# A change to a kernel

A Trainium2 kernel in raw Bass. Each change is traced through the code before it is run; then its result is given, and at the end why.

## The inputs

From the reference program:

~~~python
D_MODEL = 1024
BATCH = 1
SEQ = 256
DEPTH = 2
GRID_W = 64
CTX_LEN = 256
LN_EPS = 1e-5
HEAD_DIM = 64
N_HEADS_A = D_MODEL // (2 * HEAD_DIM)
V_DIM = 2 * HEAD_DIM
QK_W = N_HEADS_A * 2 * HEAD_DIM
V_W = N_HEADS_A * V_DIM
ATTN_OUT = V_W
ATTN_SCALE = HEAD_DIM ** -0.5
Q_BLOCK = 128
ROPE_BASE = 10000.0
ROPE_AXIS_PAIRS = HEAD_DIM // 4
CHUNK = 128
SGU_GROUPS = 4
SGU_W = D_MODEL // 2
SGU_GC = SGU_W // SGU_GROUPS
AB_IN = 2 * QK_W + V_W + 2 * SGU_W
AB_OUT = ATTN_OUT + SGU_W
AB_SPLITS = [QK_W, 2 * QK_W, 2 * QK_W + V_W, 2 * QK_W + V_W + SGU_W]
POOL_WINDOWS = (2, 4, 8, 16)
N_POOL_GROUPS = len(POOL_WINDOWS)
POOL_W = D_MODEL
POOL_GC = POOL_W // N_POOL_GROUPS
P_HEADS = 8
N_KEYS = 128
N_EXPERTS = N_KEYS * N_KEYS
P_TOPK = 16
D_KEY = 256
D_KEY_HALF = D_KEY // 2
PEER_BLOCK = 128
N_MIXERS = 2
N_MOBA = (DEPTH + 1) // 2
N_GDN = DEPTH // 2
MOBA_HEAD_DIM = 128
MOBA_HEADS = D_MODEL // MOBA_HEAD_DIM
MOBA_WIDTH = MOBA_HEADS * MOBA_HEAD_DIM
MOBA_BLOCK = 256
def setup_inputs(seed=0):
    out = dict(first_inputs(seed))
    for name, value in second_inputs(seed + 1).items():
        if name != "x":
            out[name + "_2"] = value
    return out
def setup_inputs(seed=0):
    import zlib
    import numpy as np
    out = dict(_drawn_inputs(seed))
    spreads = {}
    factors = {'ada_b': 2.736,
     'diff_lam': 5.426,
     'diff_norm_g': 7.489,
     'sgu_ln_g': 8.0,
     'sgu_ln_b': 29.767,
     'sgu_b': 7.094,
     'pool_scale': 4.979,
     'ln_g_2': 11.692,
     'ln_b_2': 12.06,
     'gdn_norm_w_2': 49.764}
    for name, (base, spread) in spreads.items():
        noise = np.random.default_rng([zlib.crc32(name.encode()), seed]).standard_normal(out[name].shape)
        drawn = base * np.exp(spread * noise) if base else spread * noise
        out[name] = __import__('jax').numpy.asarray(drawn.astype(out[name].dtype))
    for name, factor in factors.items():
        out[name] = (out[name] * factor).astype(out[name].dtype)
    return out
~~~

## The kernel

This version passes the check below. Parts that the changes do not touch are left out, as marked.

~~~python
import math
import numpy as np
import concourse.bass as bass
from concourse import mybir
F = mybir.dt.float32
U32 = mybir.dt.uint32
ALU = mybir.AluOpType
ACT = mybir.ActivationFunctionType
AX = mybir.AxisListType.X
NEG = -1e30
ALPHA = 4.0 ** 0.25
F16 = mybir.dt.float16
R = mybir.dt.float32r
# ... lines 14 to 74 left out
    at, out = 0, {}
# ... lines 76 to 106 left out
    def up(self):
        self.n += 1
        return self.sem
    def at(self, k):
        assert k > 0
        return self.sem, self.base + k
    def now(self):
        return self.sem, self.n
class Signals(dict):
# ... lines 116 to 122 left out
    def of(self, *names):
        return [self[x] for x in names]
    def here(self, *names):
        for x in names:
            if x not in self:
                self.passing.add(x)
        return [self[x] for x in names]
# ... lines 130 to 135 left out
def build(nc, w, cst_d, prm_d, rows_d, cnd_d, x_d, xT_d, cT_d, sguw_d, lng_d, out_d):
    pe, dve, act, pool, sp = nc.tensor, nc.vector, nc.scalar, nc.gpsimd, nc.sync
    sg = Signals(nc)
# ... lines 139 to 156 left out
    PS = nc.alloc_psum_tensor("PS", [128, 8, 512], F)
# ... lines 158 to 165 left out
        at, n = CONST_AT[name]
        return CP[:, at:at + n]
    ident, ones, iota, iota16 = cp("ident"), cp("ones"), cp("iota"), cp("iota16")
    def prm(name):
        at, n = PRM_AT[name]
        return PR[:, at:at + n]
    def row(name):
        at, n = ROW_AT[name]
# ... lines 174 to 189 left out
    def slot_of(kind, i):
        s = ITEM[kind, i] % RING
        return ring[:, s * 2048:(s + 1) * 2048]
    def loaded(kind, i):
        n = ITEM[kind, i]
        return full[n % RING], 16 * (n // RING + 1)
    def read_of(kind, i):
        return was_read[ITEM[kind, i] % RING]
    def read_done(kind, i):
        n = ITEM[kind, i]
        return was_read[n % RING], n // RING + 1
    def sp_ring():
        for n, (kind, i) in enumerate(STREAM):
            s = n % RING
            src = w[kind][i]
            if n >= RING:
                sp.wait_ge(was_read[s], n // RING)
            sp.dma_start(ring[:, s * 2048:s * 2048 + src.shape[1]], src).then_inc(full[s], 16)
# ... lines 208 to 227 left out
    def projT3(hi, lo, b, HH, HL, out, ready=lambda c: None):
        h3, l3 = (z.rearrange("p (c f) -> p c f", c=8) for z in (hi, lo))
        sl = slice(b * 128, (b + 1) * 128)
        for c in range(8):
            ready(c)
            t = mm3(out, (h3[:, c, sl], l3[:, c, sl]), (HH[:, c, :], HL[:, c, :]), c == 0, c == 7)
        return t
    def projR3(hi, lo, tb, HH, HL, out, ready=lambda c: None):
        h3, l3 = (z.rearrange("p (c f) -> p c f", c=8) for z in (hi, lo))
        sl = slice(tb * 128, (tb + 1) * 128)
# ... lines 238 to 241 left out
    def transpose4(bank, src, k0=0):
        for j in range(4):
            t = pe.transpose(PS[:, bank, j * 128:(j + 1) * 128], src(j), ident)
        return t
    def dve_ada(kind, n, cond, cols):
        wt = slot_of(kind, n)
        dve.wait_ge(*loaded(kind, n))
# ... lines 249 to 252 left out
        t.then_inc(read_of(kind, n), 1)
    def dve_ada_end(kind, n, cols, bias, scales):
        dve.wait_ge(*read_done(kind, n))
# ... lines 256 to 259 left out
    def dve_gate(cols, work):
        diagonal, = sg.of("gate_diagonal")
        dve.tensor_tensor(work.rearrange("p (c m) -> p c m", c=8), ident.unsqueeze(1).to_broadcast([128, 8, 128]),
                          cols.unsqueeze(2).to_broadcast([128, 8, 128]), ALU.mult).then_inc(diagonal.up(), 1)
    def pe_gate(work, banks):
        diagonal, sums = sg.of("gate_diagonal", "gate_sums")
# ... lines 266 to 268 left out
    def act_gate(banks):
        sums, gate = sg.of("gate_sums", "gate")
# ... lines 271 to 273 left out
    def pool_ln(i):
        ln, moved = sg.of("ln_loaded", "ln_done")
        if i:
            pool.wait_ge(*moved.now())
        for j in range(2):
            src = lng_d[2 * i + j:2 * i + j + 1, :].rearrange("a d -> (a d)").partition_broadcast(128)
            pool.dma_start(LN[:, 1024 * j:1024 * j + 1024], src).then_inc(ln.sem, 16)
# ... lines 281 to 283 left out
    def dve_ln(i, y_of, order=TILES, gated=None, mod=None):
        st, mv, rs, nm = ln_parts()
        gate, var, sd, nrm, moved = sg.of("gate", "ln_var", "ln_sd", "ln_shift", "ln_done")
# ... lines 287 to 294 left out
        dve.wait_ge(*(gated or gate.at(1)))
# ... lines 296 to 302 left out
        for k, (tb, nh) in enumerate(order):
            sl = slice(nh * 512, nh * 512 + 512)
            dve.wait_ge(*y_of(k))
            dve.tensor_tensor(tmp[:, tb, sl], PS[:, YB[tb][nh], :], GR[:, sl], ALU.mult).then_inc(d.up(), 1)
            dve.wait_ge(*d.now())
            dve.scalar_tensor_tensor(xs[:, tb, sl], xs[:, tb, sl], ALPHA, tmp[:, tb, sl],
# ... lines 309 to 315 left out
            dve.bn_stats(st[:, o:o + 6], xs[:, tb, sl]).then_inc(d.up(), 1)
# ... lines 317 to 325 left out
    def dve_ln_gain(i, after):
        ln, moved = sg.of("ln_loaded", "ln_done")
        dve.wait_ge(ln.sem, 32 * (i + 1))
        for tb in range(2):
# ... lines 330 to 335 left out
    def act_ln():
        st, mv, rs, nm = ln_parts()
        var, sd, nrm, scale = sg.of("ln_var", "ln_sd", "ln_shift", "ln_scaled")
# ... lines 339 to 349 left out
    def pe_turn():
        scale, turned, part = sg.of("ln_scaled", "x_turned", "turned_part")
        for tb in range(2):
            pe.wait_ge(*scale.at(tb + 1))
            for c in range(8):
                at = c % 2 * 256 + tb * 128
                t = pe.transpose(PS[:, 4 + c // 2, at:at + 128], xs[:, tb, c * 128:(c + 1) * 128], ident)
# ... lines 357 to 361 left out
    def act_hT(i, HH):
        sc, sh = FM[:, 0:8], FM[:, 8:16]
        h_dve, h_hi = sg.of("h_dve", "h_hi")
# ... lines 365 to 371 left out
        def high(q, *ready):
            act.wait_ge(*ready)
            act.copy(HH[:, 2 * q:2 * q + 2, :], hT[:, 2 * q:2 * q + 2, :]).then_inc(h_hi.up(), 1)
        one = scaled(1)
        high(0, *h_dve.at(1))
        high(1, *one)
        three = scaled(3)
        high(2, *h_dve.at(2))
        high(3, *three)
    def dve_hT(i, HH, HL):
        sc, sh = FM[:, 0:8], FM[:, 8:16]
        h_dve, h_hi, h_lo = sg.of("h_dve", "h_hi", "h_lo")
# ... lines 384 to 389 left out
        for q in range(4):
            dve.wait_ge(*h_hi.at(q + 1))
            c = slice(2 * q, 2 * q + 2)
            dve.tensor_tensor(HL[:, c, :], hT[:, c, :], HH[:, c, :].bitcast(F), ALU.subtract).then_inc(h_lo.up(), 1)
# ... lines 394 to 396 left out
    class Parts:
# ... lines 398 to 400 left out
        def of(self, m):
            return self.slots[m % self.n]
    NEXT = ["wq0", "pin", "wq1", "min", "gin"]
    def act_next(i, b, *slot_free):
        split, = sg.of("split")
        act.wait_ge(*loaded(NEXT[i], b))
        act.wait_ge(*slot_free)
        act.copy(HI[:, 2048 * b:2048 * b + 2048], slot_of(NEXT[i], b)).then_inc(split.up(), 1)
    def dve_next(i, b):
        split, = sg.of("split")
        dve.wait_ge(split.sem, 2 * i + b + 1)
        dve.tensor_tensor(LO[:, 2048 * b:2048 * b + 2048], slot_of(NEXT[i], b), HI[:, 2048 * b:2048 * b + 2048].bitcast(F),
                          ALU.subtract).then_inc(read_of(NEXT[i], b), 1)
    def act_hi(parts, kind, i, m, *slot_free):
        hi, = sg.of("hi")
        act.wait_ge(*loaded(kind, i))
        if m >= parts.n:
            act.wait_ge(*slot_free)
        act.copy(parts.of(m)[0], slot_of(kind, i)).then_inc(hi.up(), 1)
    def dve_lo(parts, kind, i, m):
        hi, = sg.of("hi")
        h, l = parts.of(m)
        dve.wait_ge(*hi.at(m + 1 - parts.first))
        dve.tensor_tensor(l, slot_of(kind, i), h.bitcast(F), ALU.subtract).then_inc(read_of(kind, i), 1)
    def pool_lo(parts, kind, i, m):
        hi, = sg.of("hi")
# ... lines 427 to 433 stand in the diff
            hi, lo = parts.of(m0 + n)
# ... lines 435 to 440 stand in the diff
                sl = slice(tb * 128, (tb + 1) * 128)
                o = PS[:, YB[tb][nh], :]
                for c in range(4):
                    kc = kg * 4 + c
                    t = mm3(o, (HH[:, kc, sl], HL[:, kc, sl]), (h3[:, c, :], l3[:, c, :]), kc == 0, kc == 7)
                if kg:
                    t.then_inc(y.up(), 1)
                elif tb:
                    t.then_inc(group.up(), 1)
    def rows3_end(n, groups):
        y, group = sg.of("y_done", "group")
        return y.at(n + 1) if n % 2 else group.at(groups + n // 2 + 1)
    condT = prm("cond").rearrange("p (c z) -> p c z", z=2)
    ar = Arena()
    qT = ar.get("qT", 2048, "p (h t) -> p h t", h=8)
# ... lines 456 to 485 left out
    def pe_start():
        silu, mod_rows, rows_in, mod_cols = sg.here("silu", "mod_rows", "rows_in", "mod_cols")
        def turn(q):
            pe.wait_ge(*rows_in.at(q + 1))
            for o in range(4 * q, 4 * q + 4):
                t = pe.transpose(PS[:, 4, 2 * o:2 * o + 2], rows2[:, 128 * o:128 * o + 128], ident[0:2, 0:2])
            t.then_inc(mod_cols.up(), 1)
        pe.wait_ge(*silu.at(1))
        for n in range(8):
            wt = slot_of("adn", n).rearrange("p (c f) -> p c f", c=8)
            pe.wait_ge(*loaded("adn", n))
            for c in range(8):
                t = mm(PS[0:2, n // 2, n % 2 * 256:n % 2 * 256 + 256], condT[:, c, :], wt[:, c, :], c == 0, c == 7)
            t.then_inc(read_of("adn", n), 1)
# ... lines 500 to 504 left out
    def act_start():
        silu, x_in, x_hi, rows_in = sg.here("silu", "x_in", "x_hi", "rows_in")
        act.wait_ge(fetched["prm"], 16)
        act.activation(prm("cond"), prm("cond"), ACT.Silu).then_inc(silu.up(), 1)
        act.wait_ge(fetched["c"], 16)
        act.activation(CR[:, :], CR[:, :], ACT.Silu).then_inc(silu.up(), 1)
        for q in range(4):
            act.wait_ge(*read_done("adn", 2 * q + 1))
# ... lines 513 to 521 left out
    def dve_start():
# ... lines 523 to 525 left out
        both = PS[:, 4, 0:32].rearrange("p (o z) -> p z o", z=2)
# ... lines 527 to 538 left out
        for q in range(2):
            dve.wait_ge(*x_hi.at(q + 1))
            c = slice(4 * q, 4 * q + 4)
            dve.tensor_tensor(XL[:, c, :], hT[:, c, :], XH[:, c, :].bitcast(F), ALU.subtract).then_inc(x_lo.up(), 1)
    def dve_context():
# ... lines 544 to 549 left out
        dve.tensor_tensor(YL, hcT, YH.bitcast(F), ALU.subtract).then_inc(x_lo.up(), 1)
# ... lines 551 to 566 left out
    def dve_unit_norm():
        lam_sum, evac, var = sg.here("lam_sum", "evac", "unit_var")
# ... lines 569 to 575 left out
        dve.wait_ge(*evac.at(8))
        for tb in range(2):
# ... lines 578 to 588 left out
    def dve_unit_v():
# ... lines 590 to 592 left out
        dve.tensor_tensor(lam[:, 2:3], lam[:, 0:1], lam[:, 1:2], ALU.subtract).then_inc(d.up(), 1)
# ... lines 594 to 599 left out
        for tb in range(2):
            dve.tensor_scalar(gv[:, tb, :], gv[:, tb, :], mv[:, 2 * tb:2 * tb + 1], rs[:, tb:tb + 1],
                              ALU.subtract, ALU.mult).then_inc(d.up(), 1)
# ... lines 603 to 606 left out
    def pe_unit_mix():
        v, mixed = sg.here("unit_v", "unit_mixed")
        pe.wait_ge(fetched["sguw"], 16)
        for tb in range(2):
            pe.wait_ge(*v.at(tb + 1))
            for g4 in range(4):
                sl = slice(g4 * 128, (g4 + 1) * 128)
                t = mm(PS[:, 6 + tb, sl], sguw[:, g4, :], gv[:, tb, sl], True, True)
            t.then_inc(mixed.up(), 1)
    def dve_unit_gate():
        mixed, u = sg.here("unit_mixed", "unit_gated")
        for tb in range(2):
            dve.wait_ge(*mixed.at(tb + 1))
            for g4 in range(4):
                sl = slice(g4 * 128, (g4 + 1) * 128)
                t = dve.scalar_tensor_tensor(gu[:, tb, sl], PS[:, 6 + tb, sl], prm("sgub")[:, g4:g4 + 1],
# ... lines 623 to 626 left out
        for tb in range(2):
# ... lines 628 to 631 left out
        for tb in range(2):
# ... lines 633 to 635 left out
    def dve_unit_lo():
        u_hi, = sg.here("unit_hi")
        for tb in range(2):
            sl = slice(tb * 128, (tb + 1) * 128)
            dve.wait_ge(*u_hi.at(tb + 1))
            dve.tensor_tensor(UL[:, :, sl], PS[:, 6 + tb, :].rearrange("p (g q) -> p g q", g=4),
                              UH[:, :, sl].bitcast(F), ALU.subtract).then_inc(d.up(), 1)
    def pe_ab():
        x_lo, group, evac, rot, sin = sg.here("x_lo", "group", "evac", "rotated", "rope_sin")
        def rotate(r):
            i = AB_OF_ROPE[r]
            pe.wait_ge(*evac.at(i + 1))
# ... lines 648 to 650 left out
        for m, n in enumerate(AB_ORDER):
            hi, lo = ab.of(m)
            pe.wait_ge(*read_done("abin", n))
# ... lines 654 to 657 left out
            for i, z, b, r in ab_of(n):
                H, L = (XH, XL) if z == "x" else (YH, YL)
                if i >= 6:
                    was = AB_GROUPS[i - 6][3]
                    pe.wait_ge(*(evac.at(i - 5) if was is None else sin.at(was + 1)))
# ... lines 663 to 671 left out
    def act_ab():
        group, evac, rot, cos = sg.here("group", "evac", "rotated", "rope_cos")
        def hi(m):
            act_hi(ab, "abin", AB_ORDER[m], m, *(group.at(AB_ENDS[m - 2]) if m >= 2 else ()))
        for m, n in enumerate(AB_ORDER):
# ... lines 677 to 680 left out
            for i, z, b, r in ab_of(n):
                act.wait_ge(*group.at(i + 1))
                src = PS[:, i % 6, 0:256]
                at = n % 4 * 256
                if r is not None:
# ... lines 686 to 688 left out
                    act.copy(raws[r % 2], src).then_inc(evac.up(), 1)
                elif n < 8:
                    act.copy(kT[:, (2 * n + b) % 8, 0:256], src).then_inc(evac.up(), 1)
                elif n < 12:
                    act.copy(va[:, (2 if z == "x" else 0) + b, at:at + 256], src).then_inc(evac.up(), 1)
                else:
                    act.activation(gg[:, b, at:at + 256], src, ACT.Gelu_apprx_tanh).then_inc(evac.up(), 1)
# ... lines 696 to 699 left out
    def dve_ab():
        evac, rot, cos, sin, add = sg.here("evac", "rotated", "rope_cos", "rope_sin", "rope_add")
        def rotate(r):
            i = AB_OF_ROPE[r]
            dst, tm = rope_dst(r), tms[r % 2]
            dve.wait_ge(*evac.at(i + 1))
# ... lines 706 to 766 left out
    UNITS = [(h, qb) for h in range(8) for qb in range(2)]
    NU = len(UNITS)
    def about_hi(m):
        n, (out_hi,) = ABOUT_ORDER[m], sg.here("out_hi")
        act.wait_ge(*loaded("about", n))
        if m >= 2:
            act.wait_ge(*about_end(m - 2))
        act.copy(bo.of(m)[0], slot_of("about", n)).then_inc(out_hi.up(), 1)
    def about_lo(m):
        n, (out_hi,) = ABOUT_ORDER[m], sg.here("out_hi")
        dve.wait_ge(*out_hi.at(m + 1))
        dve.tensor_tensor(bo.of(m)[1], slot_of("about", n), bo.of(m)[0].bitcast(F), ALU.subtract).then_inc(
# ... lines 779 to 782 left out
    def pe_attention():
        s_, e_, comb, tr, at_, o_, oc = sg.here(
            "scores", "exps", "combined", "p_turned", "p_kept", "o_done", "o_kept")
        for step in range(NU + 3):
            u = step
            if u < NU:
                h, qb = UNITS[u]
                for m in range(2):
                    i = 2 * u + m
                    if i >= 4:
                        pe.wait_ge(*e_.at(i - 3))
# ... lines 794 to 796 left out
            if 0 <= u < NU:
# ... lines 798 to 800 left out
                transpose4(4 + u % 2, lambda j: pA[u % 2][:, j * 128:(j + 1) * 128]).then_inc(tr.up(), 1)
            u = step - 3
            if 0 <= u < NU:
                h, qb = UNITS[u]
                pe.wait_ge(*at_.at(u + 1))
                if u >= 2:
                    pe.wait_ge(*oc.at(u - 1))
# ... lines 808 to 810 left out
                t.then_inc(o_.up(), 1)
    def dve_attention():
        s_, mx, e_, comb, o_, oc = sg.here("scores", "maxima", "exps", "combined", "o_done", "o_kept")
        for step in range(NU + 3):
            u = step
            if u < NU:
                s8 = stt[u % 3]
                for m in range(2):
# ... lines 819 to 824 left out
                    dve.tensor_scalar(s8[:, 2 + m:3 + m], s8[:, m:m + 1], -0.125, None, ALU.mult).then_inc(mx.up(), 1)
            u = step - 1
            if 0 <= u < NU:
                s8, P, Am = stt[u % 3], pP[u % 3], pA[u % 2]
                dve.wait_ge(*e_.at(2 * u + 2))
# ... lines 830 to 839 left out
            if 0 <= u < NU:
                h, qb = UNITS[u]
# ... lines 842 to 846 left out
    def act_attention():
        mx, e_, comb, tr, at_, o_, oc, sq = sg.here(
            "maxima", "exps", "combined", "p_turned", "p_kept", "o_done", "o_kept", "o_squares")
        for step in range(NU + 4):
# ... lines 851 to 867 left out
            if 0 <= u < NU:
                h, qb = UNITS[u]
# ... lines 870 to 879 left out
    def dve_head_norm():
        ms, rms, normed, sq, oc = sg.here("o_ms", "o_rms", "o_normed", "o_squares", "o_kept")
# ... lines 882 to 895 left out
    def pe_about():
        normed, tr, kept, y, gate, part, lo, e_ = sg.here(
            "o_normed", "o_turned", "o_in", "y_done", "gate", "part_done", "o_lo", "exps")
        def item(m):
# ... lines 900 to 902 left out
            for tb in range(2):
                sl = slice(tb * 128, (tb + 1) * 128)
# ... lines 905 to 923 left out
    def dve_about():
        y, tr, o_hi, lo = sg.here("y_done", "o_turned", "o_in", "o_lo")
# ... lines 926 to 937 left out
    def act_about():
        ms, rms, tr, kept = sg.here("o_ms", "o_rms", "o_turned", "o_in")
# ... lines 940 to 963 left out
    def peer(layer, gate_cols, next_mod, extra, pool_extra=None, act_extra=None):
        ar = Arena()
        sp_ = Parts(2)
        HH, HL = (ar.get("h_part", 2048, "p (c t) -> p c t", dt=R, c=8) for _ in range(2))
# ... lines 968 to 1160 left out
        def dve_route():
# ... lines 1162 to 1202 left out
            dve.tensor_tensor(e3, b3, b3[:, :, 0:1].to_broadcast([128, 16, 16]), ALU.subtract).then_inc(exps_.up(), 1)
# ... lines 1204 to 1214 left out
            dve.tensor_tensor(gT[:, 1, :], gf, gT[:, 0, :], ALU.subtract).then_inc(g_lo.up(), 1)
# ... lines 1216 to 1284 left out
        def act_v(s, kind, i, b):
            act.wait_ge(*loaded(kind, i))
# ... lines 1287 to 1294 left out
            act.copy(v_at(s)[0], half(kind, i, b)).then_inc(v_hi.up(), 1)
# ... lines 1296 to 1298 left out
        def dve_last_v(m):
# ... lines 1300 to 1303 left out
            if m % 2:
                dve.tensor_tensor(l, half(down_, m // 2, 1), h.bitcast(F), ALU.subtract).then_inc(read_of(down_, m // 2), 1)
            else:
                dve.tensor_tensor(l, half(down_, m // 2, 0), h.bitcast(F), ALU.subtract).then_inc(v_lo.up(), 1)
        def dve_gated(s, between=lambda: None):
# ... lines 1309 to 1318 left out
            dve.tensor_tensor(Cl, Cs[s % 2], Ch.bitcast(F), ALU.subtract).then_inc(c_lo.up(), 1)
# ... lines 1320 to 1324 left out
        def pe_down(s):
# ... lines 1326 to 1328 left out
            if s < N0:
                pe.wait_ge(*read_done(uv, s))
            elif (s - N0) % 2:
                pe.wait_ge(*read_done(down_, (s - N0) // 2))
            else:
                pe.wait_ge(*v_lo.at((s - N0) // 2 + 1))
            for tb in range(2):
                sl = slice(tb * 128, (tb + 1) * 128)
# ... lines 1337 to 1394 left out
        def dve_experts():
# ... lines 1396 to 1406 left out
            def u_lo_of(s):
                h, l = u_at(s + LEAD)
                dve.wait_ge(*u_hi.at(s + LEAD + 1))
                dve.tensor_tensor(l, half(uv, s, 0), h.bitcast(F), ALU.subtract).then_inc(u_lo.up(), 1)
# ... lines 1411 to 1414 left out
            for s in range(128):
                if s < N0:
# ... lines 1417 to 1420 left out
                    dve.tensor_tensor(l, half(uv, s, 1), h.bitcast(F), ALU.subtract).then_inc(read_of(uv, s), 1)
# ... lines 1422 to 1467 left out
    def pool_cond():
        pool.wait_ge(*read_done("ada1", 23))
        pool.dma_start(CR[:, :], cnd_d[2].partition_broadcast(128)).then_inc(fetched["c2"], 16)
    def act_cond():
        act.wait_ge(fetched["c2"], 16)
        act.activation(CR[:, :], CR[:, :], ACT.Silu).then_inc(sg["cond2"].up(), 1)
# ... lines 1474 to 1478 left out
    HH, HL = (ar.get("h_part", 2048, "p (c t) -> p c t", dt=R, c=8) for _ in range(2))
# ... lines 1480 to 1483 left out
    def pe_pool():
        group, evac, mixed, m_in, e_mm, e_in, h_lo, e_lo = sg.here(
            "group", "evac", "mixed", "m_in", "e_done", "e_in", "h_lo", "e_lo")
        gate, = sg.here("gate")
        for n in range(4):
            hi, lo = pl.of(n)
            pe.wait_ge(*read_done("pin", n))
            for tb in range(2):
                projR3(hi, lo, tb, HH, HL, PS[:, 2 * n + tb, 0:256], *([pe_h] if n + tb == 0 else [])).then_inc(group.up(), 1)
        pe.wait_ge(*evac.at(8))
# ... lines 1494 to 1501 left out
        wt = slot_of("pgrp", 0).rearrange("p (g c e) -> p g c e", g=4, c=2)
        pe.wait_ge(*loaded("pgrp", 0))
        pe.wait_ge(*m_in.at(8))
        for c in range(8):
# ... lines 1506 to 1510 left out
            else:
                t.then_inc(read_of("pgrp", 0), 1)
        pe_rows3(pl, "pout", 4, HH, HL, lambda tb: pe.wait_ge(*e_lo.at(4)))
    def act_pool():
        group, evac, mixed, m_in, e_mm, e_in, e_hi = sg.here("group", "evac", "mixed", "m_in", "e_done", "e_in", "e_hi")
        def hi(n):
            act_hi(pl, "pin", n, n, *group.at(2 * n - 2))
        act_hT(1, HH)
        for n in range(4):
            if 1 <= n < 3:
                hi(n + 1)
            for tb in range(2):
                act.wait_ge(*group.at(2 * n + tb + 1))
                act.copy(z[:, tb, n * 256:(n + 1) * 256], PS[:, 2 * n + tb, 0:256]).then_inc(evac.up(), 1)
# ... lines 1525 to 1529 left out
        for c in range(8):
            act.wait_ge(*(e_mm.at(c + 1) if c < 7 else read_done("pgrp", 0)))
            act.activation(eT[:, c, :], PS[:, c, 0:256], ACT.Copy, scale=prm("psc")[:, c:c + 1]).then_inc(e_in.up(), 1)
            if c % 2:
                act.wait_ge(*e_in.at(c + 1))
                act.copy(HH[:, c - 1:c + 1, :], eT[:, c - 1:c + 1, :]).then_inc(e_hi.up(), 1)
        act_hi(pl, "pout", 1, 5, *group.at(8))
        for n in (2, 3):
            act_hi(pl, "pout", n, 4 + n, *rows3_end(n - 2, 8))
        act_next(2, 0, *rows3_end(2, 8))
        act_ln()
        act_next(2, 1, *rows3_end(3, 8))
    def dve_pool():
        e_hi, e_lo, y, evac = sg.here("e_hi", "e_lo", "y_done", "evac")
        dve_hT(1, HH, HL)
# ... lines 1545 to 1549 left out
        for q in range(4):
            dve.wait_ge(*e_hi.at(q + 1))
            c = slice(2 * q, 2 * q + 2)
            dve.tensor_tensor(HL[:, c, :], eT[:, c, :], HH[:, c, :].bitcast(F), ALU.subtract).then_inc(e_lo.up(), 1)
# ... lines 1554 to 1569 left out
    sg.stage()
    dve.wait_ge(*sg["cond2"].now())
    def dve_mod2():
        for l in range(2):
            dve_ada_end(f"ad2{l}", 11, mod2[l], prm(f"a2{l}"), (8,))
    peer(1, mod1[:, 40:48], (mod2[0][:, 8:16], mod2[0][:, 0:8]),
         [lambda n=n, l=l: dve_ada(f"ad2{l}", n, CR[:, :], mod2[l]) for l in range(2) for n in range(12)]
         + [dve_mod2])
    ar = Arena()
    mo = Parts(2, tuple(ar.get("third", 2048, dt=R) for _ in range(2)))
    HH, HL = (ar.get("h_part", 2048, "p (c t) -> p c t", dt=R, c=8) for _ in range(2))
    qT = ar.get("qT", 2048, "p (h t) -> p h t", h=8)
    kT = ar.get("kT", 2048, "p (h t) -> p h t", h=8)
    va = ar.get("va", 2048, "p (b e) -> p b e", b=2)
    zT = ar.get("zT", 2048, "p (h t) -> p h t", h=8)
    oT = ar.get("oT", 2048, "p (h t) -> p h t", h=8)
# ... lines 1586 to 1592 stand in the diff
                i = 2 * n + b
                if i >= 6:
                    pe.wait_ge(*evac.at(i - 5))
                out = PS[:, i % 6, 0:256]
                t = projR3(hi, lo, b, HH, HL, out) if 8 <= n < 12 else projT3(hi, lo, b, HH, HL, out, *([pe_h] if i == 0 else []))
                t.then_inc(group.up(), 1)
            if n == 8:
                pe_gate(TMP[:, 0:1024], [6, 7])
    def act_moba():
        group, evac = sg.here("group", "evac")
# ... lines 1603 to 1610 stand in the diff
                h = i % 8
                src = PS[:, i % 6, 0:256]
# ... lines 1613 to 1629 stand in the diff
            if n == 8:
                dve_gate(mod2[0][:, 16:24], TMP[:, 0:1024])
    def pool_moba():
        pool.wait_ge(*turned_bank(3, 3))
        pool.dma_start(cm, cst_d[:, CONST_AT["causal"][0]:CONST_AT["causal"][0] + 128]).then_inc(fetched["causal"], 16)
        pool_ln(4)
    pe_moba()
    act_moba()
    dve_moba()
    pool_moba()
    meet()
    gate_moba = sg["gate"].now()
    sg.stage()
    SC2 = 128.0 ** -0.5
# ... lines 1644 to 1653 stand in the diff
                h, qb = UNITS[u]
                nk = 128 * (qb + 1)
# ... lines 1656 to 1669 stand in the diff
                h, qb = UNITS[u]
                pe.wait_ge(*kept.at(u + 1))
                if u >= 2:
                    pe.wait_ge(*oc.at(u - 1))
                for j in range(qb + 1):
# ... lines 1675 to 1686 stand in the diff
            if u < NU:
                h, qb = UNITS[u]
                nk = 128 * (qb + 1)
                Sm, s4 = sS2[u % 3], stt2[u % 4]
                dve.wait_ge(*s_.at(u + 1))
                if u >= 3:
                    dve.wait_ge(*tr.at(u - 2))
                if qb:
                    dve.tensor_tensor(Sm[:, nk - 128:nk], PS[:, u % 3, nk - 128:nk], cm, ALU.add)
                    dve.tensor_copy(Sm[:, 0:128], PS[:, u % 3, 0:128]).then_inc(s_in.up(), 1)
                else:
                    dve.tensor_tensor(Sm[:, 0:128], PS[:, u % 3, 0:128], cm, ALU.add).then_inc(s_in.up(), 1)
                dve.wait_ge(*s_in.at(u + 1))
                if u >= 4:
                    dve.wait_ge(*nrm.at(u - 3))
                dve.tensor_reduce(s4[:, 0:1], Sm[:, 0:nk], AX, ALU.max).then_inc(d.up(), 1)
                dve.wait_ge(*d.now())
                dve.tensor_scalar(s4[:, 1:2], s4[:, 0:1], -SC2, None, ALU.mult).then_inc(mx.up(), 1)
            u = step - 1
            if 0 <= u < NU:
                h, qb = UNITS[u]
                nk = 128 * (qb + 1)
                Sm, s4 = sS2[u % 3], stt2[u % 4]
                dve.wait_ge(*e_.at(u + 1))
                dve.reciprocal(s4[:, 3:4], s4[:, 2:3]).then_inc(d.up(), 1)
                dve.wait_ge(*d.now())
                dve.tensor_scalar(Sm[:, 0:nk], Sm[:, 0:nk], s4[:, 3:4], None, ALU.mult).then_inc(nrm.up(), 1)
            u = step - 3
            if 0 <= u < NU:
# ... lines 1716 to 1745 stand in the diff
                h, qb = UNITS[u]
                nk = 128 * (qb + 1)
                Sm, s4 = sS2[u % 3], stt2[u % 4]
                act.wait_ge(*mx.at(u + 1))
                act.activation(Sm[:, 0:nk], Sm[:, 0:nk], ACT.Exp, bias=s4[:, 1:2], scale=SC2,
                               accum_out=s4[:, 2:3]).then_inc(e_.up(), 1)
            u = step - 2
            if 0 <= u < NU:
                h, qb = UNITS[u]
                nk = 128 * (qb + 1)
                act.wait_ge(*tr.at(u + 1))
# ... lines 1757 to 1772 stand in the diff
    pe_moba2()
    dve_moba2()
    act_moba2()
    pe_turn()
    ar.close()
    sg.stage()
    ar = Arena()
    Y = ar.get("Y", 6144, "p (n t) -> p n t", n=24)
    Z = ar.get("Z", 2048, "p (t e) -> p t e", t=2)
    gc0 = CONST_AT["utri"][0]
    GC = ar.get("GC", CONST_AT["gdn_end"][0] - gc0)
    EG = ar.get("EG", 17)
    D = ar.get("D", 2048, "p (n e) -> p n e", n=16)
    DT = ar.get("DT", 2048, "p (n e) -> p n e", n=16)
    ar2 = Arena()
    cvs = [ar2.get("cv", 260)[:, 0:259] for _ in range(4)]
    gd = Parts(2, tuple(ar2.get("third", 2048, dt=R) for _ in range(2)))
    HH, HL = (ar2.get("h_part", 2048, "p (c t) -> p c t", dt=R, c=8) for _ in range(2))
    def gc(name):
        at, n = CONST_AT[name]
# ... lines 1793 to 1813 left out
    GDN_AT = {x: i for i, x in enumerate(GDN_BANKS)}
    def pe_gdn():
        group, evac, sq, ssum, normed, recip, root, ab_mm, g_in, cum, gcol, dbank, dread, h_lo = sg.here(
            "group", "evac", "squares", "sums", "normed", "reciprocals", "roots", "ab_done", "g_ready", "cumulated",
            "g_cols", "d_done", "d_read", "h_lo")
        def bank_free(i):
            if i >= 6:
                what, k = GDN_BANKS[i - 6]
                pe.wait_ge(*(evac.at(k + 1) if what == "group" else normed.at(k + 1)))
        for n in range(16):
            hi, lo = gd.of(n)
            pe.wait_ge(*read_done("gin", n))
            for b in range(2):
# ... lines 1827 to 1829 left out
                t = projR3(hi, lo, b, HH, HL, out) if n >= 12 else projT3(hi, lo, b, HH, HL, out, *([pe_h] if i == 0 else []))
                t.then_inc(group.up(), 1)
            if n == 0:
                pe.wait_ge(*loaded("gab", 0))
                wt = slot_of("gab", 0)[:, 0:128].rearrange("p (c f) -> p c f", c=8)
# ... lines 1835 to 1837 left out
                t.then_inc(read_of("gab", 0), 1)
# ... lines 1839 to 1857 left out
            if n in DECAY_AT:
# ... lines 1859 to 1863 left out
                elif k == 1:
# ... lines 1865 to 1868 left out
    def act_gdn():
        group, evac, sq, ssum, conv, root = sg.here("group", "evac", "squares", "sums", "convolved", "roots")
# ... lines 1871 to 1874 left out
        act_hT(4, HH)
# ... lines 1876 to 1884 left out
        for n in range(16):
            if n + 2 < 16:
                hi(n + 2)
            while done < min(2 * n, 24):
                act.wait_ge(*conv.at(done + 1))
                act.activation(Y[:, done, :], Y[:, done, :], ACT.Silu).then_inc(a.up(), 1)
# ... lines 1891 to 1896 left out
            if n in (13, 15):
                act.wait_ge(*(sg["d_read"].at(2) if n == 13 else d_diff.at(1)))
                m = slice(0, 8) if n == 13 else slice(8, 16)
# ... lines 1900 to 1905 left out
            for b in range(2):
                i = 2 * n + b
                src = PS[:, GDN_AT["group", i] % 6, 0:256]
                act.wait_ge(*group.at(i + 1))
                if n >= 12:
                    m = (n - 12) * 256
                    act.activation(Z[:, b, m:m + 256], src, ACT.Silu).then_inc(evac.up(), 1)
# ... lines 1913 to 1915 left out
                act.copy(cvs[i % 4][:, 3:259], src)
                act.activation(Y[:, i, :], src, ACT.Copy, scale=cw[:, i, 3:4]).then_inc(evac.up(), 1)
            if n in (5, 9):
                act.wait_ge(*ssum.at(1 if n == 5 else 2))
                act.wait_ge(*eps_in.at(1))
                act.wait_ge(*read_done("gab", 0))
                act.activation(rnorm(n // 9), PS[0:4, 6, :], ACT.Sqrt, bias=eps[0:4, :]).then_inc(root.up(), 1)
    def dve_gdn():
        spread, normed, recip, evac, conv, a_in, b_in, g_sp, g_ea, g_in, cum, gcol, dbank, dread, d_diff, d_exp, root, eps_in = sg.here(
            "spread", "normed", "reciprocals", "evac", "convolved", "a_biased", "b_in", "softplus", "a_exp", "g_ready", "cumulated", "g_cols", "d_done",
            "d_read", "d_diff", "d_exp", "roots", "eps_in")
        dve_hT(4, HH, HL)
        dve_next(4, 1)
        ab_ = PS[:, 7, 0:32].rearrange("p (t s h) -> p t s h", t=2, s=2)
        dve.wait_ge(*read_done("gab", 0))
# ... lines 1931 to 1951 left out
        for n in range(16):
            if n + 2 < 16:
                dve_lo(gd, "gin", n + 2, n + 2)
            for b in range(2):
# ... lines 1956 to 1959 left out
                dve.wait_ge(*evac.at(i + 1))
# ... lines 1961 to 1989 left out
            if n in DECAY_AT:
# ... lines 1991 to 1995 left out
                for h4 in range(4):
                    m = n0 + h4
                    src = PS[:, bk, h4 * 128:(h4 + 1) * 128]
# ... lines 1999 to 2004 left out
            if n == 13:
                dve.wait_ge(*dread.at(4))
                dve.tensor_tensor(EG[:, 0:8], glast, gcm[:, 0:8], ALU.subtract).then_inc(d_diff.up(), 1)
# ... lines 2008 to 2130 left out
    def dve_inverse():
# ... lines 2132 to 2142 left out
        def first_x(u):
            sl = slice(4 * u, 4 * u + 4)
            dve.wait_ge(*l_in.at(u + 1))
            dve.tensor_tensor(Xm[:, sl, :], Lm[:, sl, :], b16(gc("m1"), 4), ALU.mult).then_inc(d.up(), 1)
            dve.wait_ge(*d.now())
            dve.tensor_tensor(Xm[:, sl, :], b16(ident, 4), Xm[:, sl, :], ALU.subtract).then_inc(x0.up(), 1)
        def first_nt(u):
            sl = slice(4 * u, 4 * u + 4)
            dve.wait_ge(*lt_in.at(u + 1))
            dve.tensor_tensor(NTs[0][:, sl, :], LT[:, sl, :], b16(gc("mt2"), 4), ALU.mult).then_inc(nt.up(), 1)
# ... lines 2153 to 2163 left out
        for li, b in enumerate(LEVELS):
# ... lines 2165 to 2168 left out
            for q in range(4):
                sl = slice(4 * q, 4 * q + 4)
# ... lines 2171 to 2198 left out
    HH, HL = (ar3.get("h_part", 2048, "p (c t) -> p c t", dt=R, c=8) for _ in range(2))
# ... lines 2200 to 2202 left out
    def head_mm(bank, x, y, at_x, at_y, first=True, last=True):
# ... lines 2204 to 2206 left out
    def pe_delta():
        u_mm, w_mm, s_mm, o_mm, v_mm = sg.here("u_done", "w_done", "state_done", "o_done", "v_done")
        u_in, w_in, s_in, v_in, o_in, nrm, tr = sg.here(
# ... lines 2210 to 2242 left out
    def act_delta():
        u_mm, s_mm, o_mm, v_mm = sg.here("u_done", "state_done", "o_done", "v_done")
        u_in, s_in, v_in, o_in, sq, ms, rms, tr, o_hi = sg.here(
# ... lines 2246 to 2285 left out
    def dve_delta():
        w_mm, w_in, sq, ms, rms, nrm, tr, o_hi, o_lo, v_in, y = sg.here(
# ... lines 2288 to 2325 left out
    for tb in range(2):
# ... lines 2327 to 2355 left out
        return nc.dram_tensor(name, x.shape, F, kind="ExternalInput").ap()
# ... lines 2357 to 2398 left out
~~~

## The check

Each version is built for the chip and then run in the instruction-level simulator with its race detector on. The run must end, and the outputs must be finite and agree with the reference within bounds. A version can fail by a data race, a semaphore race, a deadlock, NaN or inf, wrong values, a read of memory that it has not written, or a refusal by the build. The simulator fills memory that was never written with NaN and refuses most reads of bytes that still belong to an earlier tile.

## Change 1, to the kernel above

~~~diff
--- before.py
+++ after.py
@@ -427,7 +427,7 @@
         h, l = parts.of(m)
         pool.wait_ge(*hi.at(m + 1 - parts.first))
         pool.tensor_tensor(l, slot_of(kind, i), h.bitcast(F), ALU.subtract).then_inc(read_of(kind, i), 1)
-    def pe_rows3(parts, kind, m0, HH, HL, k_first):
+    def pe_rows3(parts, kind, m0, HH, HL, k_first, k_item=lambda n: None):
         y, = sg.of("y_done")
         group, = sg.of("group")
         for n in range(4):
@@ -435,6 +435,7 @@
             h3, l3 = (z.rearrange("p (c f) -> p c f", c=4) for z in (hi, lo))
             nh, kg = n // 2, n % 2
             pe.wait_ge(*read_done(kind, n))
+            k_item(n)
             for tb in range(2):
                 if n == 0:
                     k_first(tb)
@@ -1586,7 +1587,7 @@
     cm = ar.get("cm", 128)
     def pe_moba():
         group, evac = sg.here("group", "evac")
-        for n in range(16):
+        for n in range(12):
             hi, lo = mo.of(n)
             pe.wait_ge(*read_done("min", n))
             for b in range(2):
@@ -1603,8 +1604,8 @@
         def hi(n):
             act_hi(mo, "min", n, n, *(group.at(2 * n - 4) if n >= 3 else ()))
         act_hT(3, HH)
-        for n in range(16):
-            if n + 2 < 16:
+        for n in range(12):
+            if n + 2 < 14:
                 hi(n + 2)
             for b in range(2):
                 i = 2 * n + b
@@ -1613,17 +1614,15 @@
                 act.wait_ge(*group.at(i + 1))
                 if n < 8:
                     act.copy((qT if n < 4 else kT)[:, h, :], src).then_inc(evac.up(), 1)
-                elif n < 12:
+                else:
                     act.copy(va[:, b, (n - 8) * 256:(n - 7) * 256], src).then_inc(evac.up(), 1)
-                else:
-                    act.activation(zT[:, h, :], src, ACT.Silu).then_inc(evac.up(), 1)
             if n == 8:
                 act_gate([6, 7])
     def dve_moba():
         dve_hT(3, HH, HL)
         dve_next(3, 1)
-        for n in range(16):
-            if n + 2 < 16:
+        for n in range(12):
+            if n + 2 < 14:
                 dve_lo(mo, "min", n + 2, n + 2)
             if n == 0:
                 dve_ln_gain(3, turned_of(3))
@@ -1644,10 +1643,29 @@
     sS2 = [ar.get("S", 256) for _ in range(3)]
     pT2 = [ar.get("PT", 384) for _ in range(2)]
     stt2 = [SM[:, 8 * i:8 * i + 4] for i in range(4)]
-    OUT_AT = {3: 0, 7: 1}
+    Z_AT = {2 * k + 1: k for k in range(8)}
+    SPLIT_AT = {0: ("min", 14), 5: ("min", 15), 9: ("mout", 0), 13: ("mout", 1)}
+    def weights_at(kind, i):
+        return mo.of(i if kind == "min" else 16 + i)
+    def weights_free(kind, i):
+        z_mm, = sg.here("z_done")
+        if kind == "min":
+            return z_mm.at(2) if i == 15 else ()
+        return z_mm.at(4 + 2 * i) if i < 3 else rows3_end(0, 0)
+    def act_weights(kind, i):
+        w_hi, = sg.here("weights_hi")
+        act.wait_ge(*loaded(kind, i))
+        act.wait_ge(*weights_free(kind, i)) if weights_free(kind, i) else None
+        act.copy(weights_at(kind, i)[0], slot_of(kind, i)).then_inc(w_hi.up(), 1)
+    def dve_weights(kind, i, k):
+        w_hi, = sg.here("weights_hi")
+        h_, l_ = weights_at(kind, i)
+        dve.wait_ge(*w_hi.at(k))
+        dve.tensor_tensor(l_, slot_of(kind, i), h_.bitcast(F), ALU.subtract).then_inc(read_of(kind, i), 1)
     def pe_moba2():
         s_, s_in, nrm, tr, kept, o_, oc, o_lo = sg.here(
             "scores", "s_in", "normed", "p_turned", "p_kept", "o_done", "o_kept", "o_lo")
+        z_mm, z_in = sg.here("z_done", "z_in")
         for step in range(NU + 3):
             u = step
             if u < NU:
@@ -1656,14 +1674,22 @@
                 if u >= 3:
                     pe.wait_ge(*s_in.at(u - 2))
                 mm(PS[:, u % 3, 0:nk], qT[:, h, qb * 128:(qb + 1) * 128], kT[:, h, 0:nk], True, True).then_inc(s_.up(), 1)
+            if step in Z_AT:
+                k = Z_AT[step]
+                n, b = 12 + k // 2, k % 2
+                if b == 0:
+                    pe.wait_ge(*read_done("min", n))
+                if k >= 2:
+                    pe.wait_ge(*z_in.at(k - 1))
+                projT3(*mo.of(n), b, HH, HL, PS[:, 5, b * 256:b * 256 + 256]).then_inc(z_mm.up(), 1)
             u = step - 2
             if 0 <= u < NU:
                 h, qb = UNITS[u]
                 pe.wait_ge(*nrm.at(u + 1))
-                if u >= 3:
-                    pe.wait_ge(*kept.at(u - 2))
+                if u >= 2:
+                    pe.wait_ge(*kept.at(u - 1))
                 for j in range(qb + 1):
-                    t = pe.transpose(PS[:, 3 + u % 3, j * 128:(j + 1) * 128], sS2[u % 3][:, j * 128:(j + 1) * 128], ident)
+                    t = pe.transpose(PS[:, 3 + u % 2, j * 128:(j + 1) * 128], sS2[u % 3][:, j * 128:(j + 1) * 128], ident)
                 t.then_inc(tr.up(), 1)
             u = step - 3
             if 0 <= u < NU:
@@ -1675,12 +1701,11 @@
                     t = mm(PS[:, 6 + u % 2, 0:128], va[:, j, h * 128:(h + 1) * 128], pT2[u % 2][:, j * 128:(j + 1) * 128],
                            j == 0, j == qb)
                 t.then_inc(o_.up(), 1)
-        pe.wait_ge(*o_lo.at(4))
-        pe_rows3(mo, "mout", 16, HH, HL, lambda tb: None)
+        pe_rows3(mo, "mout", 16, HH, HL, lambda tb: pe.wait_ge(*o_lo.at(2)), lambda n: pe.wait_ge(*o_lo.at(4)) if n == 1 else None)
     def dve_moba2():
         s_, s_in, mx, e_, nrm, o_, oc, o_hi, o_lo, y = sg.here(
             "scores", "s_in", "maxima", "exps", "normed", "o_done", "o_kept", "o_hi", "o_lo", "y_done")
-        tr, = sg.here("p_turned")
+        tr, z_silu, o_z = sg.here("p_turned", "z_silu", "o_gated")
         dve.wait_ge(fetched["causal"], 16)
         for step in range(NU + 3):
             u = step
@@ -1716,30 +1741,30 @@
                 h, qb = UNITS[u]
                 sl = slice(qb * 128, (qb + 1) * 128)
                 dve.wait_ge(*o_.at(u + 1))
-                dve.tensor_tensor(oT[:, h, sl], PS[:, 6 + u % 2, 0:128], zT[:, h, sl], ALU.mult).then_inc(oc.up(), 1)
-                if h % 2 and qb:
-                    c = slice(h - 1, h + 1)
-                    dve.wait_ge(*o_hi.at(h // 2 + 1))
-                    dve.tensor_tensor(HL[:, c, :], oT[:, c, :], HH[:, c, :].bitcast(F), ALU.subtract).then_inc(o_lo.up(), 1)
-            if step in OUT_AT:
-                n = OUT_AT[step]
-                h_, l_ = mo.of(16 + n)
-                dve.wait_ge(*sg["out_hi"].at(n + 1))
-                dve.tensor_tensor(l_, slot_of("mout", n), h_.bitcast(F), ALU.subtract).then_inc(read_of("mout", n), 1)
+                dve.tensor_copy(oT[:, h, sl], PS[:, 6 + u % 2, 0:128]).then_inc(oc.up(), 1)
+            if step in SPLIT_AT:
+                dve_weights(*SPLIT_AT[step], list(SPLIT_AT).index(step) + 1)
+        def gated(c):
+            dve.wait_ge(*z_silu.at(c + 1))
+            dve.wait_ge(*oc.at(4 * c + 4))
+            dve.tensor_tensor(oT[:, 2 * c:2 * c + 2, :], oT[:, 2 * c:2 * c + 2, :], zT[:, 2 * c:2 * c + 2, :],
+                              ALU.mult).then_inc(o_z.up(), 1)
+        def low(c):
+            m = slice(2 * c, 2 * c + 2)
+            dve.wait_ge(*o_hi.at(c + 1))
+            dve.tensor_tensor(HL[:, m, :], oT[:, m, :], HH[:, m, :].bitcast(F), ALU.subtract).then_inc(o_lo.up(), 1)
+        gated(0)
+        for c in range(4):
+            if c < 3:
+                gated(c + 1)
+            low(c)
         for n in (2, 3):
-            h_, l_ = mo.of(16 + n)
-            dve.wait_ge(*sg["out_hi"].at(n + 1))
-            dve.tensor_tensor(l_, slot_of("mout", n), h_.bitcast(F), ALU.subtract).then_inc(read_of("mout", n), 1)
+            dve_weights("mout", n, 3 + n)
         dve_ln(4, lambda k: y.at(k + 1), gated=gate_moba, mod=(mod2[1][:, 8:16], mod2[1][:, 0:8]))
         dve_next(4, 0)
     def act_moba2():
-        mx, e_, tr, kept, o_, oc, o_hi, out_hi = sg.here(
-            "maxima", "exps", "p_turned", "p_kept", "o_done", "o_kept", "o_hi", "out_hi")
-        def out(n):
-            act.wait_ge(*loaded("mout", n))
-            if n == 3:
-                act.wait_ge(*rows3_end(0, 0))
-            act.copy(mo.of(16 + n)[0], slot_of("mout", n)).then_inc(out_hi.up(), 1)
+        mx, e_, tr, kept, o_, oc, o_hi, z_mm, z_in, z_silu, o_z = sg.here(
+            "maxima", "exps", "p_turned", "p_kept", "o_done", "o_kept", "o_hi", "z_done", "z_in", "z_silu", "o_gated")
         for step in range(NU + 3):
             u = step
             if u < NU:
@@ -1757,16 +1782,25 @@
                 if u >= 2:
                     act.wait_ge(*o_.at(u - 1))
                 act.copy(pT2[u % 2][:, 0:nk], PS[:, 3 + u % 3, 0:nk]).then_inc(kept.up(), 1)
-            u = step - 3
-            if 0 <= u < NU:
-                h, qb = UNITS[u]
-                if h % 2 and qb:
-                    act.wait_ge(*oc.at(u + 1))
-                    act.copy(HH[:, h - 1:h + 1, :], oT[:, h - 1:h + 1, :]).then_inc(o_hi.up(), 1)
-            if step in OUT_AT:
-                out(OUT_AT[step])
-        out(2)
-        out(3)
+            if step - 1 in Z_AT:
+                k = Z_AT[step - 1]
+                act.wait_ge(*z_mm.at(k + 1))
+                act.copy(zT[:, k, :], PS[:, 5, k % 2 * 256:k % 2 * 256 + 256]).then_inc(z_in.up(), 1)
+            if step in SPLIT_AT:
+                act_weights(*SPLIT_AT[step])
+        def silu(c):
+            act.wait_ge(*z_in.at(2 * c + 2))
+            act.activation(zT[:, 2 * c:2 * c + 2, :], zT[:, 2 * c:2 * c + 2, :], ACT.Silu).then_inc(z_silu.up(), 1)
+        def high(c):
+            act.wait_ge(*o_z.at(c + 1))
+            act.copy(HH[:, 2 * c:2 * c + 2, :], oT[:, 2 * c:2 * c + 2, :]).then_inc(o_hi.up(), 1)
+        silu(0)
+        for c in range(4):
+            if c < 3:
+                silu(c + 1)
+            high(c)
+        act_weights("mout", 2)
+        act_weights("mout", 3)
         act_next(4, 0, *rows3_end(2, 0))
         act_ln()
         act_next(4, 1, *rows3_end(3, 0))
~~~

### Trace

1. Hunks, in order.
- `pe_rows3` gains `k_item`, called after `read_done(kind, n)`.
- `pe_moba`, `act_moba`, `dve_moba` stop at n=12. Weight splits still run through item 13. The silu store to `zT` is gone.
- New `Z_AT`, `SPLIT_AT`, `weights_at`, `weights_free`, `act_weights`, `dve_weights` use the slots of `mo`, `ring`, and semaphores `weights_hi`, `z_done`.
- `pe_moba2`: z projections go into PSUM bank 5, with semaphores `z_done` and `z_in`. Transposes move from bank `3 + u % 3` to `3 + u % 2`, and their wait becomes `kept.at(u - 1)`. The tail waits on `o_lo` change.
- `dve_moba2`: `oT` is now a plain copy, then `gated` and `low` run after the loop.
- `act_moba2`: the z copy out of bank 5, the splits, then `silu` and `high` after the loop. The copy into `pT2` stands as context and is not altered.

2. The `k_item` hook. The default does nothing, so `pout` and other callers are unchanged. For `mout`, item 0 reads chunks kc 0 to 3, which are `HL[:, 0:4]`, written by `low(0)` and `low(1)`; `k_first` waits `o_lo.at(2)`. Item 1 reads chunks 4 to 7, and `k_item` waits `o_lo.at(4)`. Items 2 and 3 follow in PE order. This is covered.

3. Weight slots. `mo = Parts(2, third)`; its definition is left out, but `m >= parts.n` in `act_hi` together with the `n >= 3` wait in `act_moba` point to three slots. After the first stage, items 12 and 13 sit in slots 0 and 1, both split by then (`n + 2 < 14`).
- Item 14 goes to slot 2, last read by item 11 before `meet()`, so the empty wait is fine.
- Item 15 goes to slot 0 and waits `z_mm.at(2)`, when item 12's two projections (k=0, 1) are done.
- `mout` 0 is 16, slot 1, `z_mm.at(4)`: item 13 done.
- `mout` 1 is 17, slot 2, `z_mm.at(6)`: item 14 done.
- `mout` 2 is slot 0, `z_mm.at(8)`; `mout` 3 is slot 1, `rows3_end(0, 0)`, i.e. `group.at(1)`, item 0 done.
The DVE counts are 1 to 4 in the loop, then `3 + n` = 5 and 6, matching six ACT increments in the same order.

4. Could the splits deadlock? ACT at step 5 waits z 2, which PE issues at step 3. At step 9 it waits z 4, issued at step 7; at step 13, z 6, issued at step 11. PE at step 9 (k=4) needs item 14, split by DVE at step 0. At step 13 (k=6) it needs item 15, split at step 5. No cycle appears.

5. HH and HL reuse. `high(c)` writes HH while projections read it: could k=7 still be running? PE issues k=7 at step 15, and ACT at step 16 waits `z_mm.at(8)` before its copy, ahead of every `high`. `low(c)` waits `o_hi`, which follows. `gated(c)` waits `oc.at(4c + 4)`, exactly units of heads 2c and 2c+1, and `z_silu`. Safe.

6. Transposes. The writer is `pe.transpose(PS[:, 3 + u % 2, ...])`. The reader in `act_moba2` is still
`act.copy(pT2[u % 2][:, 0:nk], PS[:, 3 + u % 3, 0:nk])`.
Banks by unit:
- u=0: written 3, read 3.
- u=1: written 4, read 4.
- u=2: written 3, read 5.
- u=3: written 4, read 3.
- u=4: written 3, read 4.
- u=5: written 4, read 5.
- u=15: written 4, read 3.
So from u=2 on, the copy mostly takes the wrong bank; only units with u mod 6 of 0 or 1 agree. Bank 5 now holds z columns.

7. Is the u=2 read of bank 5 ordered with PE's writes there? ACT reads `PS[:, 5, 0:128]` at its step 4, after `tr.at(3)`, and gives `kept` 3. Next PE write to those columns is k=2 at PE step 5, `PS[:, 5, 0:256]`. PE's waits before it:
- step 4 transposes: `nrm.at(3)`, `kept.at(1)`;
- step 4 product for u=1: `kept.at(2)`;
- step 5 scores: `s_in.at(3)`;
- step 5 projection: `read_done("min", 13)`, met in the previous stage, and `z_in.at(1)`, which ACT gives at its step 2.
None follows `kept` 3. `s_in` 3 comes from DVE at its step 2, also ahead of the copy. So PE may write bank 5 columns 0 to 255 while ACT reads columns 0 to 127: the same bytes, unordered.

8. A second instance. The u=3 copy reads bank 3 and gives `kept` 4. The u=4 transpose writes bank 3 after `kept.at(3)` only. Its other wait, `nrm.at(5)`, depends on exps of u=4, which ACT issues at its step 4, before the u=3 copy at step 5. Thus that write and that read are unordered too. The wait `kept.at(u - 1)` fits a reader at `3 + u % 2`, not this one.

9. Bank sharing by column halves. k=1 at PE step 3 writes bank 5 columns 256 to 511 with no wait on `z_in`, while ACT's copy of k=0 may read columns 0 to 255 at its step 2. The Trainium skill's PSUM page says TensorE writing and ScalarE reading one bank and quadrant at once collide, even on disjoint columns, and says to guard by bank. From k=2 on, `z_in.at(k - 1)` again covers only the matching half, not the other. That is another unordered pair on one bank.

10. Values. Even with lucky timing, u=2 would feed z projections as attention weights into `pT2`, and u=3 would feed u=2's or u=4's transposed probabilities. The result would be finite but wrong. All of bank 5 columns 0 to 255 were written by k=0 before u=2's read, so no unwritten read arises at u=2.

11. Weighing. The splits, the HH/HL reuse and the tail waits hold. The stale `3 + u % 3` in the ACT copy gives certain wrong values, judged at the end of the run, and also unordered accesses to the same PSUM bytes (u=2 against k=2, u=3 against the u=4 transpose), plus the half-bank sharing of step 9. The race detector meets these during the run, before any output comparison. The forecast is a data race on PSUM, with wrong values behind it.

Verdict before the run: it fails with a data race (chance of passing: 2 in 100).

### Result

The version failed with a data race.

~~~text
PsumBankConflict: PSUM bank conflict (core 0): Activation READ(PS) and the earlier PE WRITE(PS) both use PSUM bank 5, partitions 0-31, and nothing orders them: the earlier instruction is PE instruction #16758 and engine Activation is only synchronized with PE instructions through #16738.
Prior Instruction I-30676 :  PE Matmult out=[dt.float32@PS_set+2816:[[4096, 128], [1, 256]]] in=[dt.float32r@h_part143_set+1536:[[2048, 128], [1, 256]], dt.float32r@HI_set+1664:[[4096, 128], [1, 128]]] start_tensor_calc=False stop_tensor_calc=False tile_size=(128, 128) tile_position=(0, 0) 
Current Instruction I-31385 : ACT TensorCopy wait:S[down_done83]>=148 out=[dt.float32@zT148_set:[[2048, 128], [1, 256]]] in=[dt.float32@PS_set+2560:[[4096, 128], [1, 256]]]  update:S[cols_pool89]++1
~~~

## Trying a fix

Step 9 found it: PE #16758 writes +2816, bank 5's upper half for k=1, while ACT's k=0 copy reads +2560. Every projection must wait for the preceding z copy, `z_in.at(k)`. Step 6's stale `3 + u % 3` in the `pT2` copy needs mending too.

~~~diff
--- before.py
+++ after.py
@@ -1680,6 +1680,6 @@
                 if b == 0:
                     pe.wait_ge(*read_done("min", n))
-                if k >= 2:
-                    pe.wait_ge(*z_in.at(k - 1))
+                if k >= 1:
+                    pe.wait_ge(*z_in.at(k))
                 projT3(*mo.of(n), b, HH, HL, PS[:, 5, b * 256:b * 256 + 256]).then_inc(z_mm.up(), 1)
             u = step - 2
@@ -1782,5 +1782,5 @@
                 if u >= 2:
                     act.wait_ge(*o_.at(u - 1))
-                act.copy(pT2[u % 2][:, 0:nk], PS[:, 3 + u % 3, 0:nk]).then_inc(kept.up(), 1)
+                act.copy(pT2[u % 2][:, 0:nk], PS[:, 3 + u % 2, 0:nk]).then_inc(kept.up(), 1)
             if step - 1 in Z_AT:
                 k = Z_AT[step - 1]
~~~

Projection k at PE step 2k+1 now waits for copy k-1, which ACT makes at step 2k and which needs PE only through step 2k, so no cycle arises. The `pT2` copy reads the bank the transpose wrote, and `kept.at(u - 1)` is the count of the unit two earlier. The remaining risk is a fault hidden in left-out code, such as the ring or the `Parts` slots; the printed counts agree, so a pass is likely. Chance of passing: 88 in 100.

The patched version passed the check.

The patched version passes, though it was not run on a chip. The run confirms both hunks together and neither alone. Both are cures, and everything the change set out to do stays. Given up is the overlap of one z projection with the copy of the other half. "Every projection must wait" is too wide: k=0 has no preceding z copy, and `if k >= 1` leaves it out.

## Why change 1 failed

The rule is that PSUM is guarded per bank and quadrant, not by address; the message and the Trainium skill's PSUM page both bear it out. Before the change the z projections ran in `pe_moba`, each in bank `i % 6` under `evac.at(i - 5)`, so no two shared a bank without a copy between.

The second fault has its own rule: writer, reader and reuse wait must name one bank sequence. PE and ACT both used `3 + u % 3` before, under `kept.at(u - 2)`.

A chip would be harmed too: by that page an overlap raises PSUM_COLLISION and mostly corrupts the read, and the stale bank index gives wrong probabilities on any schedule.

The trace in hindsight. Step 9 decided it: it names the pair of accesses in the message. Step 10 is false in part: even units have qb = 0, so their transposes write only columns 0 to 127 of bank 3. The u=3 copy reads columns 0 to 255, so its second half would be data left in the bank from before this stage's transposes, not the probabilities of u=2 or u=4; the forecast of wrong values stands.

Step 11 put the pairs of steps 7 and 8 ahead of that of step 9, though they lie later: ACT reads at its steps 4 and 5, while the reported read is at its step 2. Those pairs and the wrong values of step 10 were not reached by the failing run; the patched version has neither, since it reads `3 + u % 2`. Step 3 inferred three slots of `mo` from `n >= 3`, as the body of the class `Parts` is left out; the patched version keeps that slot scheme. The result settles that disjoint halves of a bank count as a conflict.

To carry over. When a change packs two results into halves of one PSUM bank, check that each TensorE write is also ordered, before or after, against another engine's access to the other half in the same quadrant; when it renumbers banks, check writer, reader and reuse wait together.
